# A change to a kernel

A Trainium2 kernel in Tile. Each change is traced through the code before it is run; then its result is given, and at the end why.

## The inputs

From the reference program:

~~~python
D_MODEL = 1024
BATCH = 1
SEQ = 512
DEPTH = 1
CHUNK = 64
D_BRANCH = D_MODEL // 2
D_CONV = D_BRANCH
CONV_WIDTH = 3
D_RWKV = D_BRANCH
RWKV_HEAD_DIM = 64
RWKV_HEADS = D_RWKV // RWKV_HEAD_DIM
DECAY_LORA = 64
AICL_LORA = 64
GATE_LORA = 128
MEM_LEN = 256
MEM_HEADS = 4
D_MEM = D_BRANCH
MEM_HEAD_DIM = D_MEM // MEM_HEADS
N_BRANCH = 3
D_IN_PROJ = 3 * D_CONV + 3 * D_RWKV + D_MEM
N_GROUPS = 8
EXPERTS_PER_GROUP = 8
N_EXPERTS = N_GROUPS * EXPERTS_PER_GROUP
TOP_K = 2
D_EXPERT = 512
ROUTE_BLOCK = 128
NORM_EPS = 1e-6
GN_EPS = 64e-5
kernel_name = "hybrid_conv_rwkv7_memxattn_hmoe_block"
~~~

The reference program's inputs, by name, type and shape:

~~~text
x: float32 [1, 512, 1024]
mem: float32 [1, 256, 1024]
g_mix: float32 [1, 1024]
g_mem: float32 [1, 1024]
w_in: float32 [1, 1024, 3584]
conv_w: float32 [1, 512, 3]
mu_rkv: float32 [1, 3, 512]
mu_wag: float32 [1, 3, 1024]
w_lora1: float32 [1, 1024, 64]
w_lora2: float32 [1, 64, 512]
w0: float32 [1, 512]
a_lora1: float32 [1, 1024, 64]
a_lora2: float32 [1, 64, 512]
a0: float32 [1, 512]
g_lora1: float32 [1, 1024, 128]
g_lora2: float32 [1, 128, 512]
k_k: float32 [1, 512]
k_a: float32 [1, 512]
r_k: float32 [1, 8, 64]
ln_x_w: float32 [1, 512]
ln_x_b: float32 [1, 512]
w_kv_mem: float32 [1, 1024, 1024]
w_branch: float32 [1, 3, 512, 1024]
w_gate: float32 [1, 1024, 3072]
b_gate: float32 [1, 3072]
w_o: float32 [1, 1024, 1024]
g_ffn: float32 [1, 1024]
w_router_group: float32 [1, 1024, 8]
b_router_group: float32 [1, 8]
w_router_expert: float32 [1, 1024, 64]
b_router_expert: float32 [1, 64]
w_exp_gate: float32 [1, 64, 1024, 512]
w_exp_up: float32 [1, 64, 1024, 512]
w_exp_down: float32 [1, 64, 512, 1024]
g_final: float32 [1024]
~~~

## The kernel

This version passes the check below. Parts that the changes do not touch are left out, as marked.

~~~python
from contextlib import ExitStack
from itertools import chain, islice
import concourse.bass as bass
import concourse.tile as tile
from concourse import mybir
from concourse._compat import with_exitstack
F32 = mybir.dt.float32
F32R = mybir.dt.float32r
I32 = mybir.dt.int32
U32 = mybir.dt.uint32
AF = mybir.ActivationFunctionType
OP = mybir.AluOpType
AX = mybir.AxisListType
BF = mybir.dt.bfloat16
PSUM = bass.MemoryType.PSUM
T, D, MEM = 512, 1024, 256
NT, ND = T // 128, D // 128
HD, C, NC = 64, 64, 8
DEC = 0.6065306597126334
EPS, GN_EPS = 1e-6, 64e-5
def _spans(widths):
    out, o = {}, 0
    for n, w in widths:
        out[n] = (o, o + w)
        o += w
    return out, o
_COLS = [("g_mix", 8), ("g_mem", 8), ("mu_wag", 24), ("conv_w", 12), ("mu_rkv", 12), ("w0", 4),
         ("a0", 4), ("k_k", 4), ("k_a", 4), ("r_k", 4), ("b_gate", 24), ("g_ffn", 8)]
PV, NPV = _spans(_COLS)
_CC = [("bones", 128), ("mask_e", 128), ("mask_o", 128), ("strict", 64), ("id2", 64)]
CC, NCC = _spans(_CC)
_RC = [("iota", 128), ("tri", 128), ("e64", 64), ("b16", 16)]
RC, NRC = _spans(_RC)
NG, NO = 32, 16
CAP = 64
EV, OD = slice(0, 64), slice(64, 128)
@with_exitstack
def block_kernel(ctx, tc, I, out, dbg=None):
    nc = tc.nc
    const = ctx.enter_context(tc.tile_pool(name="const", bufs=1))
    pv = const.tile([128, NPV], F32, name="pv")
    ident = const.tile([128, 128], F32, name="ident")
    sr = const.tile([128, 1], F32, name="sr")
    one = const.tile([128, 1], F32, name="one")
    nc.vector.memset(one, 1.0)
    nc.scalar.activation(sr, one, AF.Sqrt)
    def par(name, i=0, n=None):
        a, b = PV[name]
        return pv[:, a + i:(b if n is None else a + i + n)]
    def f(ap):
        return ap.bitcast(F32)
    cnt = [0]
    psum = ctx.enter_context(tc.tile_pool(name="psum", bufs=1, space=PSUM))
    pro = ctx.enter_context(ExitStack())
    keep = pro.enter_context(tc.tile_pool(name="keep", bufs=1))
    wpool = {"f": pro.enter_context(tc.tile_pool(name="wf", bufs=2))}
    def split(hi, lo, src):
        nc.scalar.activation(hi, src, AF.Copy)
        nc.vector.tensor_tensor(lo, src, f(hi), op=OP.subtract)
    def split_w(src, shape, tag="f"):
        n = 3 if tag == "f" else 2
        wh = wpool[tag].tile([128] + shape, F32R, name="wh", bufs=n)
        wl = wpool[tag].tile([128] + shape, F32R, name="wl", bufs=n)
        nc.scalar.activation(wh, src, AF.Copy)
        cnt[0] += 1
        eng = nc.gpsimd if cnt[0] % 3 else nc.vector
        eng.tensor_tensor(wl, src, f(wh), op=OP.subtract)
        return wh, wl
    def mm3(ps, wh, wl, xh, xl, nk, first=True, last=True, skip=False):
        for k in range(nk):
            for i, (w, x) in enumerate(((wh, xh), (wh, xl), (wl, xh))):
                nc.tensor.matmul(ps, w(k), x(k), start=first and k == 0 and i == 0,
                                 stop=last and k == nk - 1 and i == 2, skip_group_check=skip)
    def dense_t(ps, t, xh, xl, nk=8, tag="f", first=True, last=True, skip=False):
        for k0 in range(0, nk, 4):
            wh, wl = split_w(t[:, k0:k0 + 4], [4, 128], tag)
            mm3(ps, lambda k: wh[:, k], lambda k: wl[:, k], lambda k: xh(k0 + k), lambda k: xl(k0 + k), 4,
                first=first and k0 == 0, last=last and k0 + 4 == nk, skip=skip)
    def fetch(src, nk=8, tag="f"):
        ts = []
        for k0 in range(0, nk, 4):
            ts.append(wpool[tag].tile([128, 4, 128], F32, name="wsrc", bufs=4))
            nc.sync.dma_start(ts[-1], src[:, k0:k0 + 4])
        return ts
    def dense(ps, src, xh, xl, nk=8, tag="f", first=True, ts=None):
        for k0 in range(0, nk, 4):
            t = ts[k0 // 4] if ts else fetch(src[:, k0:k0 + 4], 4, tag)[0]
            dense_t(ps, t, lambda k: xh(k0 + k), lambda k: xl(k0 + k), 4, tag, first and k0 == 0, k0 + 4 == nk, not first)
    def acc_r(nm="pr", n=T):
        return psum.tile([128, n], F32, name=nm, bufs=2)
    z = [keep.tile([128, T], F32, name=f"z{m}") for m in range(ND)]
    keep2 = pro.enter_context(ExitStack())
    yk = keep2.enter_context(tc.tile_pool(name="yk", bufs=1))
    yr = [yk.tile([128, T], F32, name=f"yr{k}") for k in range(4)]
    hpool = pro.enter_context(ExitStack())
    wpool["r"] = hpool.enter_context(tc.tile_pool(name="wr", bufs=2))
    big = hpool.enter_context(tc.tile_pool(name="big", bufs=1))
    hh = big.tile([128, ND, T], F32R, name="hh")
    hl = big.tile([128, ND, T], F32R, name="hl")
    H1 = lambda k: hh[:, k]
    H2 = lambda k: hl[:, k]
    def rows(xs, src, *ts):
        for t in ts:
            nc.sync.dma_start(xs[:, t], src[t * 128:(t + 1) * 128])
    def norm_t(pool, xs, n, g, th, tl):
        ss = pool.tile([128, n], F32, name="ss")
        for t in range(n):
            junk = pool.tile([128, D], F32, name="junk")
# ... lines 109 to 112 left out
            nc.scalar.activation(s, s, AF.Sqrt)
            nc.vector.tensor_scalar(xs[:, t], xs[:, t], s, None, op0=OP.mult)
        nk = 4 // n
        for k0 in range(0, ND, nk):
            ps = psum.tile([128, nk, n, 128], F32, name="pr" if k0 // nk % 2 else "pt", bufs=2)
            for t in range(n):
                for k in range(nk):
                    nc.tensor.transpose(ps[:, k, t], xs[:, t, (k0 + k) * 128:(k0 + k + 1) * 128], ident)
            for k in range(k0, k0 + nk):
                pf = ps[:, k - k0].rearrange("p a b -> p (a b)")
                nc.scalar.activation(th[:, k], pf, AF.Copy, scale=par(g, k, 1))
                nc.vector.scalar_tensor_tensor(tl[:, k], pf, par(g, k, 1), f(th[:, k]), op0=OP.mult, op1=OP.subtract)
    rw = hpool.enter_context(tc.tile_pool(name="rw", bufs=1))
    cst = rw.tile([128, NCC], F32, name="cst")
    bones, mask_e, mask_o, strict, id2 = (cst[:, CC[n][0]:CC[n][1]] for n, _ in _CC)
    fil = hpool.enter_context(tc.tile_pool(name="fil", bufs=1))
    def kept(nm, o, n=4, dt=F32R):
        return [keep.tile([128, T], dt, name=f"{nm}{k}", tag=f"y{o + k}") for k in range(n)]
    ymh, yml = kept("ymh", 0), kept("yml", 4)
    with ExitStack() as attn:
        kv = attn.enter_context(tc.tile_pool(name="kv", bufs=1))
        km = kv.tile([128, 2, 4, MEM], F32R, name="km")
        vm = kv.tile([128, 2, 2, 512], F32R, name="vm")
        with tc.tile_pool(name="xin", bufs=1) as xin, tc.tile_pool(name="mem", bufs=1) as mp:
            mh = mp.tile([128, ND, MEM], F32R, name="mh")
            ml = mp.tile([128, ND, MEM], F32R, name="ml")
            xm = mp.tile([128, 2, D], F32, name="xm")
            xs = xin.tile([128, NT, D], F32, name="xs")
            rows(xm, I["mem"], 0)
            nc.scalar.dma_start(ident, I["ident"])
            rows(xm, I["mem"], 1)
            nc.scalar.dma_start(pv, I["pv"])
            wk = [fetch(I["w_k"][0], 8, "r")]
            rows(xs, I["x"], 0, 1)
# ... lines 147 to 149 left out
            for h in range(4):
                ps = acc_r("pr", MEM)
                dense(ps, I["w_k"][h], lambda k: mh[:, k], lambda k: ml[:, k], tag="r",
                      ts=wk[h] if h < 2 else None)
                split(km[:, 0, h], km[:, 1, h], ps)
            norm_t(xin, xs, NT, "g_mix", hh, hl)
            pvs = [psum.tile([128, T], F32, name=nm) for nm in ("pc", "pco")]
            for k in range(ND):
                wv = wpool["r"].tile([128, 512], F32, name="wv", tag="wsrc", bufs=4)
# ... lines 159 to 165 left out
            for m in range(2):
                split(vm[:, 0, m], vm[:, 1, m], pvs[m])
        at = attn.enter_context(tc.tile_pool(name="att", bufs=1))
        sc = 128.0 ** -0.5
        ah = at
        for h in range(4):
            q = ah.tile([128, 2, T], F32R, name="q", bufs=2)
            ps = acc_r("pr")
            dense(ps, I["w_in"][24 + h], H1, H2, tag="r")
            split(q[:, 0], q[:, 1], ps)
            P = ah.tile([128, NT, MEM], F32, name="P", bufs=2)
            st = ah.tile([128, 2, NT], F32, name="st", bufs=2)
            for t2 in range(2):
                ps = psum.tile([128, 2, MEM], F32, name="pt", bufs=2)
# ... lines 180 to 184 left out
                nc.vector.tensor_reduce(s[:, 0], ps, axis=AX.X, op=OP.max)
                nc.vector.tensor_scalar(s[:, 0], s[:, 0], -sc, None, op0=OP.mult)
                for i in range(2):
                    nc.scalar.activation(P[:, 2 * t2 + i], ps[:, i], AF.Exp, scale=sc, bias=s[:, 0, i:i + 1],
                                         accum_out=s[:, 1, i:i + 1])
                nc.vector.reciprocal(s[:, 1], s[:, 1])
                for i in range(2):
                    nc.vector.tensor_scalar(P[:, 2 * t2 + i], P[:, 2 * t2 + i], s[:, 1, i:i + 1], None, op0=OP.mult)
            PT = ah.tile([128, 2, 2, T], F32R, name="PT")
            for m in range(2):
                ps = acc_r("pr")
                for t in range(NT):
                    nc.tensor.transpose(ps[:, t * 128:(t + 1) * 128], P[:, t, m * 128:(m + 1) * 128], ident)
                split(PT[:, 0, m], PT[:, 1, m], ps)
            ps = acc_r("pr")
            hs = slice(h * 128, (h + 1) * 128)
            mm3(ps, lambda k: vm[:, 0, k, hs], lambda k: vm[:, 1, k, hs], lambda k: PT[:, 0, k], lambda k: PT[:, 1, k], 2)
            split(ymh[h], yml[h], ps)
    nc.scalar.dma_start(cst, I["cst"])
    tw = rw.tile([128, T], F32, name="tw")
    sgt = rw.tile([128, T], F32, name="sgt")
    w2 = rw.tile([128, 2, 512], F32, name="w2")
    nc.sync.dma_start(w2[0:64, 0], I["w_lora2"])
    nc.sync.dma_start(w2[64:128, 0], I["a_lora2"])
    nc.sync.dma_start(w2[:, 1], I["g_lora2"])
    with tc.tile_pool(name="lora", bufs=1) as lo:
        w1 = lo.tile([128, 8, 256], F32, name="w1")
        for nm, c0, n in (("w_lora1", 0, 64), ("a_lora1", 64, 64), ("g_lora1", 128, 128)):
            nc.sync.dma_start(w1[:, :, c0:c0 + n], I[nm].rearrange("(k p) c -> p k c", p=128))
        wq = lo.tile([128, 8, 256], F32, name="wq")
        mu = par("mu_wag").rearrange("p (i k) -> p i k", i=3)
        for i, (c0, n) in enumerate(((0, 64), (64, 64), (128, 128))):
            nc.vector.tensor_tensor(wq[:, :, c0:c0 + n], w1[:, :, c0:c0 + n],
                                    mu[:, i].unsqueeze(2).to_broadcast([128, 8, n]), op=OP.mult)
        nc.vector.tensor_tensor(w1, w1, wq, op=OP.subtract)
        for i in range(2):
            cs = slice(i * 128, (i + 1) * 128)
            ps = acc_r()
            dense_t(ps, wq[:, :, cs], H1, H2, tag="r")
            qs = lo.tile([128, 1 + T], F32, name="qs", bufs=2)
            nc.vector.memset(qs[:, 0:1], 0.0)
            nc.scalar.activation(qs[:, 1:], ps, AF.Copy)
            ps = acc_r()
            dense_t(ps, w1[:, :, cs], H1, H2, tag="r")
            if i == 0:
                nc.vector.tensor_tensor(tw, ps, qs[:, 0:T], op=OP.add)
                nc.scalar.activation(tw[0:64], tw[0:64], AF.Tanh)
            else:
                nc.vector.tensor_tensor(sgt, ps, qs[:, 0:T], op=OP.add)
                nc.scalar.activation(sgt, sgt, AF.Sigmoid)
    omu = rw.tile([128, 12], F32, name="omu")
    nc.vector.tensor_scalar(omu, par("mu_rkv"), -1.0, 1.0, op0=OP.mult, op1=OP.add)
    lnw = rw.tile([128, 4, HD], F32, name="lnw")
    lnb = rw.tile([128, 4, HD], F32, name="lnb")
    for nm, t in (("ln_x_w", lnw), ("ln_x_b", lnb)):
        v = I[nm].rearrange("o (q e j c) -> o q e j c", q=2, e=2, j=2)
        for e, rows in ((1, EV), (0, OD)):
            nc.scalar.dma_start(t[rows].rearrange("p (q j) c -> p q j c", q=2),
                                v[:, :, e].to_broadcast([64, 2, 2, HD]))
    def rwkv_pass(rp, ps_):
        AR = rp.tile([128, 2, NC, 4, C], F32, name="AR")
        E2 = rp.tile([128, 2, 2, NC, 128], F32, name="E2")
        U = rp.tile([128, 2, NC, C], F32, name="U", tag="uy")
        V = rp.tile([128, 2, 64 + T + 64], F32, name="V")
        bon = rp.tile([128, 2, NC], F32, name="bon")
        nc.vector.memset(V[:, :, 0:64], 0.0)
        nc.vector.memset(V[:, :, 64 + T:], 0.0)
        for j in range(2):
            p = 2 * ps_ + j
            def two(nm):
                t = rp.tile([128, 2, T], F32, name=nm, tag="b4", bufs=4)
                return t[:, 0], t[:, 1]
            r, kx = two("rk")
            for i, dst in ((1, kx), (0, r), (2, V[:, j, 64:64 + T])):
                ps = acc_r()
                dense(ps, I["w_in"][12 + 4 * i + p], H1, H2, tag="r")
                sh = rp.tile([128, 1 + T], F32, name="sh")
                nc.vector.memset(sh[:, 0:1], 0.0)
                nc.scalar.activation(sh[:, 1:], ps, AF.Copy, scale=par("mu_rkv", 4 * i + p, 1))
                nc.vector.scalar_tensor_tensor(dst, ps, omu[:, 4 * i + p:4 * i + p + 1], sh[:, 0:T],
                                               op0=OP.mult, op1=OP.add)
            sg, ai = two("sa")
            twh = rp.tile([128, 2, T], F32R, name="twh", tag="BK")
            split(twh[:, 0], twh[:, 1], tw)
            w2p = w2[:, 0].rearrange("p (q e j c) -> p q j e c", q=2, e=2, j=2)[:, ps_, j]
            wah, wal = split_w(w2p, [2, 64], "r")
            for rows, dst, b in ((EV, sg, "w0"), (OD, ai, "a0")):
                ps = acc_r()
                mm3(ps, lambda k: wah[rows].rearrange("p e c -> p (e c)"), lambda k: wal[rows].rearrange("p e c -> p (e c)"),
                    lambda k: twh[rows, 0], lambda k: twh[rows, 1], 1)
                nc.scalar.activation(dst, ps, AF.Sigmoid, bias=par(b, p, 1))
            cum, WI = two("cw")
            for c in range(NC):
                cs = slice(c * C, c * C + C)
                nc.vector.tensor_tensor_scan(cum[:, cs], one.to_broadcast([128, C]), sg[:, cs], 0.0, OP.mult, OP.add)
            nc.scalar.activation(WI, cum, AF.Exp, scale=-DEC)
            nc.vector.tensor_tensor(sg, cum, sg, op=OP.subtract)
            nc.scalar.activation(sg, sg, AF.Exp, scale=-DEC)
            nc.scalar.activation(cum, cum, AF.Exp, scale=DEC)
            WE, IW = sg, cum
            sq, kk = two("sk")
            nc.scalar.activation(sq, kx, AF.Square, scale=par("k_k", p, 1))
            ps = acc_r()
            nc.tensor.matmul(ps, bones, sq, start=True, stop=True)
            nc.vector.tensor_scalar(sq, ps, 1e-24, None, op0=OP.max)
            nc.vector.reciprocal(sq, sq)
            nc.scalar.activation(sq, sq, AF.Sqrt)
            nc.vector.scalar_tensor_tensor(kk, kx, par("k_k", p, 1), sq, op0=OP.mult, op1=OP.mult)
            nc.vector.tensor_scalar(sq, ai, 1.0, par("k_a", p, 1), op0=OP.subtract, op1=OP.mult)
            nc.vector.scalar_tensor_tensor(kx, sq, 1.0, kx, op0=OP.add, op1=OP.mult)
            nc.vector.tensor_tensor(ai, kk, ai, op=OP.mult)
            nc.vector.scalar_tensor_tensor(sq, r, par("r_k", p, 1), kx, op0=OP.mult, op1=OP.mult)
            pb = psum.tile([128, NC], F32, name="pr", bufs=2)
            for c in range(NC):
# ... lines 299 to 302 left out
            BK = rp.tile([128, NC, 2, C], F32, name="BK", tag="BK")
            def ch(t, rows):
                return t[rows].rearrange("p (c t) -> p c t", t=C)
            for rows, sa, sd, sr, sb, sk in ((EV, 0, 1, 2, 0, 1), (OD, 3, 2, 1, 1, 0)):
                nc.vector.scalar_tensor_tensor(AR[rows, j, :, sa], ch(kk, rows), -1.0, ch(WE, rows),
                                               op0=OP.mult, op1=OP.mult)
                nc.vector.tensor_tensor(BK[rows, :, sb], ch(ai, rows), ch(IW, rows), op=OP.mult)
                nc.vector.tensor_tensor(BK[rows, :, sk], ch(kx, rows), ch(IW, rows), op=OP.mult)
                nc.vector.tensor_tensor(AR[rows, j, :, sr], ch(r, rows), ch(WI, rows), op=OP.mult)
                nc.gpsimd.tensor_tensor(AR[rows, j, :, sd], id2[rows].unsqueeze(1).to_broadcast([64, NC, C]),
                                        ch(WI, rows)[:, :, C - 1:C].to_broadcast([64, NC, C]), op=OP.mult)
            for c2 in range(NC // 2):
                cc = slice(2 * c2, 2 * c2 + 2)
                pts = [psum.tile([128, 2, 256], F32, name="pt", bufs=2) for e in range(2)]
                for i in range(2):
                    c = 2 * c2 + i
                    for e, rows in ((0, EV), (1, OD)):
                        nc.tensor.matmul(pts[e][:, i, 0:192], BK[rows, c].rearrange("p s t -> p (s t)"),
                                         AR[rows, j, c, e:e + 3].rearrange("p s t -> p (s t)"),
                                         start=True, stop=True)
                for e, rows, krows, ca, cdr, sa, msk in ((0, EV, OD, 0, 64, 0, mask_e), (1, OD, EV, 128, 0, 3, mask_o)):
                    pt = pts[e]
                    nc.scalar.activation(U[rows, j, cc], pt[rows, :, ca:ca + 64], AF.Copy)
                    nc.vector.tensor_tensor(E2[:, j, e, cc], pt[:, :, cdr:cdr + 128],
                                            msk.unsqueeze(1).to_broadcast([128, 2, 128]), op=OP.mult)
                    nc.vector.tensor_tensor(AR[krows, j, cc, sa], pt[krows, :, ca:ca + 64],
                                            strict[krows].unsqueeze(1).to_broadcast([64, 2, C]), op=OP.mult)
        NB = 2 * NC
        Uf = U.rearrange("p j c t -> p (j c) t")
        Ub = rp.tile([128, 32, 32], F32, name="Ub", tag="b4", bufs=4)
        Xb = rp.tile([128, 32, 32], F32, name="Xb", tag="b4", bufs=4)
# ... lines 334 to 341 left out
        for s in range(31):
            n = 31 - s
            tmp = rp.tile([128, 256], F32, name="tmp")
# ... lines 345 to 348 left out
        X1 = rp.tile([128, 32, 32], F32, name="X1", tag="b4", bufs=4)
        XT = Ub
        Xt = rp.tile([128, NB, C], F32, name="Xt")
        nc.vector.transpose(XT.rearrange("p a b -> p (a b)"), Xb.rearrange("p a b -> p (a b)"))
        nc.vector.transpose(X1.rearrange("p a b -> p (a b)"), Xb.rearrange("p t k -> p k t"))
        for b in range(4):
            rows = slice(32 * b, 32 * b + 32)
            o = (b % 2) * 32
            nc.scalar.activation(Xt[rows, :, o:o + 32], XT[rows, :, 0:NB].rearrange("k t c -> k c t"), AF.Copy)
            if b % 2:
                nc.gpsimd.memset(Xt[rows, :, 0:32], 0.0)
        W2 = rp.tile([128, NB, 32], F32, name="W2", tag="b4", bufs=4)
        for e in range(2):
            r0, r1 = slice(64 * e, 64 * e + 32), slice(64 * e + 32, 64 * e + 64)
            pw = psum.tile([128, NB, 32], F32, name="pr", bufs=2)
            for c in range(NB):
                nc.tensor.matmul(pw[r1, c], Uf[r0, c, 32:64], X1[r0, :, c], start=True, stop=True)
            nc.scalar.activation(W2[r1], pw[r1], AF.Copy)
            pw = psum.tile([128, NB, 32], F32, name="pr", bufs=2)
            for c in range(NB):
                nc.tensor.matmul(pw[r0, c], W2[r1, c], Xt[r1, c, 32:64], start=True, stop=True)
            nc.scalar.activation(Xt[r0, :, 32:64], pw[r0], AF.Copy)
        Y = rp.tile([128, NC, 2, HD], F32, name="Y", tag="uy")
        bv = rp.tile([128, NC, 2, HD], F32, name="bv", tag="b4", bufs=4)
        RV = {}
        def window(w):
            pw = psum.tile([128, 2, 128], F32, name="pr", bufs=2)
            for j in range(2):
                nc.tensor.transpose(pw[:, j], V[:, j, 64 + w * C:64 + w * C + 128], ident)
            if w < NC - 1:
                RV[w + 1] = rp.tile([128, 2, 2, 2, HD], F32, name="RV", bufs=3)
                nc.scalar.activation(RV[w + 1][OD, :, 0], pw[OD, :, 0:64].unsqueeze(2).to_broadcast([64, 2, 2, HD]), AF.Copy)
            if w >= 0:
                nc.scalar.activation(RV[w][EV, :, 1], pw[EV, :, 64:128].unsqueeze(2).to_broadcast([64, 2, 2, HD]), AF.Copy)
                for rows, e in ((EV, 1), (OD, 0)):
                    nc.gpsimd.tensor_tensor(bv[rows, w], RV[w][rows, :, e, 0],
                                            bon[rows, :, w:w + 1].to_broadcast([64, 2, HD]), op=OP.mult)
        window(-1)
        window(0)
        for c in range(NC):
            R = RV[c]
            pch = psum.tile([128, 3, 2, 64], F32, name="pc")
            pco = psum.tile([128, 2, 64], F32, name="pco")
            RH = rp.tile([128, 2, HD], F32, name="RH")
            HE = ((0, EV, OD), (1, OD, EV))
            for e, rows, krows in HE:
                kr = slice(0, 128) if c else krows
                for j in range(2):
                    nc.tensor.matmul(pch[rows, 0, j], AR[kr, j, c, 3 * e], R[kr, j, e, 0], start=True, stop=True)
# ... lines 398 to 401 left out
            nc.vector.tensor_copy(R[EV, :, 0, 1], pch[EV, 1])
            nc.scalar.activation(R[OD, :, 1, 1], pch[OD, 1], AF.Copy)
            if c + 1 < NC:
                window(c + 1)
            for e, rows, _ in HE:
                for j in range(2):
                    o = pco[:, j] if e else pch[:, 2, j]
                    nc.tensor.matmul(o, E2[:, j, e, c], R[:, j, e, 1], start=True, stop=c == 0)
                    if c:
                        nc.tensor.matmul(o, AR[rows, j, c, 1:3].rearrange("p s t -> p (s t)"), R[rows, j, e, 0],
                                         start=False, stop=True)
            if c < NC - 1:
                nc.vector.tensor_copy(RV[c + 1][EV, :, 0, 0], pch[EV, 2])
                nc.scalar.activation(RV[c + 1][OD, :, 1, 0], pco[OD], AF.Copy)
            nc.vector.tensor_copy(Y[OD, c], pch[OD, 2])
            nc.scalar.activation(Y[EV, c], pco[EV], AF.Copy)
        st = rp.tile([128, 2, NC, 2], F32, name="st")
        Yq = rp.tile([128, NC, 2, HD], F32, name="Yq", tag="b4", bufs=4)
        bc = lambda a: a.unsqueeze(3).to_broadcast([128, NC, 2, HD])
        nc.vector.tensor_reduce(st[:, 0], Y, axis=AX.X, op=OP.add)
        nc.vector.tensor_scalar(st[:, 1], st[:, 0], 1.0 / HD, None, op0=OP.mult)
        nc.vector.tensor_tensor(Y, Y, bc(st[:, 1]), op=OP.subtract)
        nc.scalar.activation(Yq, Y, AF.Square)
        nc.vector.tensor_reduce(st[:, 0], Yq, axis=AX.X, op=OP.add)
        nc.vector.tensor_scalar(st[:, 1], st[:, 0], 1.0 / HD, GN_EPS, op0=OP.mult, op1=OP.add)
        nc.vector.reciprocal(st[:, 1], st[:, 1])
        nc.scalar.activation(st[:, 1], st[:, 1], AF.Sqrt)
        lw = lnw[:, 2 * ps_:2 * ps_ + 2].unsqueeze(1).to_broadcast([128, NC, 2, HD])
        lb = lnb[:, 2 * ps_:2 * ps_ + 2].unsqueeze(1).to_broadcast([128, NC, 2, HD])
        nc.gpsimd.tensor_tensor(bv, bv, lb, op=OP.add)
        nc.vector.tensor_tensor(Y, Y, bc(st[:, 1]), op=OP.mult)
        nc.vector.tensor_tensor(Y, Y, lw, op=OP.mult)
        nc.vector.tensor_tensor(Y, Y, bv, op=OP.add)
        sgh = rp.tile([128, 2, T], F32R, name="sgh", tag="BK")
        split(sgh[:, 0], sgh[:, 1], sgt)
        g2h, g2l = split_w(w2[:, 1, ps_ * 256:ps_ * 256 + 256], [256], "r")
        for i in range(2):
            m = 2 * ps_ + i
            ps = acc_r()
            ms = slice(i * 128, i * 128 + 128)
            mm3(ps, lambda k: g2h[:, ms], lambda k: g2l[:, ms], lambda k: sgh[:, 0], lambda k: sgh[:, 1], 1)
            nc.scalar.activation(yr[m], ps, AF.Copy)
        for half in range(2):
            ps = psum.tile([128, 4, 2, C], F32, name="pr", bufs=2)
            for c in range(4):
                nc.tensor.transpose(ps[:, c].rearrange("p e t -> p (e t)"),
                                    Y[:, half * 4 + c].rearrange("p j i -> p (j i)"), ident)
            for i in range(2):
                g = yr[2 * ps_ + i][:, half * 256:half * 256 + 256].rearrange("p (c t) -> p c t", t=C)
                nc.vector.tensor_tensor(g, ps[:, :, 1 - i], g, op=OP.mult)
    with tc.tile_pool(name="rp", bufs=1) as rp:
        rwkv_pass(rp, 0)
        rwkv_pass(rp, 1)
    def gate(n, m, dst):
        ps = acc_r("pf")
        dense(ps, I["w_gate"][8 * n + m], H1, H2)
        nc.scalar.activation(dst, ps, AF.Sigmoid, bias=par("b_gate", 8 * n + m, 1))
    def proj(n, m, yh, yl, g, first, eng=nc.gpsimd):
        ps = acc_r("pf")
        dense(ps, I["w_branch"][8 * n + m], lambda k: yh[k], lambda k: yl[k], 4)
        if first:
            nc.vector.tensor_tensor(g, ps, g, op=OP.mult)
        else:
            nc.vector.tensor_tensor(g, ps, g, op=OP.mult)
            eng.tensor_tensor(z[m], z[m], g, op=OP.add)
    for m in range(ND):
        gate(2, m, z[m])
    for m in range(ND):
        proj(2, m, ymh, yml, z[m], True)
    ych, ycl = kept("ych", 0), kept("ycl", 4)
    for ct in range(4):
        ps = acc_r("pf")
        dense(ps, I["w_in"][4 + ct], H1, H2)
        cu = fil.tile([128, T + 2], F32, name="cu")
        nc.vector.memset(cu[:, 0:2], 0.0)
        nc.scalar.activation(cu[:, 2:], ps, AF.Copy)
        ps = acc_r("pf")
        dense(ps, I["w_in"][8 + ct], H1, H2)
        nc.vector.tensor_tensor(cu[:, 2:], ps, cu[:, 2:], op=OP.mult)
        cv = fil.tile([128, T], F32, name="cv")
        nc.vector.tensor_scalar(cv, cu[:, 0:T], par("conv_w", ct, 1), None, op0=OP.mult)
        for i in (1, 2):
            nc.vector.scalar_tensor_tensor(cv, cu[:, i:i + T], par("conv_w", 4 * i + ct, 1), cv,
                                           op0=OP.mult, op1=OP.add)
        ps = acc_r("pf")
        dense(ps, I["w_in"][ct], H1, H2)
        nc.vector.tensor_tensor(cv, ps, cv, op=OP.mult)
        split(ych[ct], ycl[ct], cv)
    for m in range(ND):
        g = fil.tile([128, T], F32, name="g", bufs=2)
# ... lines 492 to 497 left out
    late = ctx.enter_context(tc.tile_pool(name="late", bufs=1, side="right"))
    nb = late.tile([128, 65], I32, name="nb")
    gft = late.tile([128, 8], F32, name="gft")
    nc.scalar.dma_start(gft, I["g_ffn"].rearrange("o (p k) -> p (o k)", p=128))
    rc = late.tile([128, NRC], F32, name="rc")
    nc.scalar.dma_start(rc, I["rc"])
    iota, tri, e64, b16 = (rc[:, RC[n][0]:RC[n][1]] for n, _ in _RC)
    rb = late.tile([128, 72], F32, name="rb")
    nc.scalar.dma_start(rb, I["b_r"].to_broadcast([128, 72]))
    identb = late.tile([128, 128], BF, name="identb")
    nc.vector.tensor_copy(identb, ident)
    nov = late.tile([128, NO + 1], I32, name="nov")
    sl = late.tile([128, 2, NT], F32, name="sl")
    vals = late.tile([128, 2, NT, 6], BF, name="vals")
    RING = (6, 1, 1)
    ring = [ctx.enter_context(tc.tile_pool(name="ringa", bufs=1, side="right"))]
    nload = [0]
    ready = []
    def slot(shape):
        i = nload[0] % sum(RING)
        nload[0] += 1
        return ring[0 if i < RING[0] else 1 if i < RING[0] + RING[1] else 2].tile(shape, F32, name=f"w{i}")
    def wload(src, parts=1):
        w = slot([128, 4096])
        n = 4096 // parts
        ready.append(w)
        for i in range(parts):
            nc.sync.dma_start(w[:, i * n:i * n + n], src[:, i * n:i * n + n])
            yield
    def w_in_p(w, e):
        return w[e].rearrange("(p k) c -> p (k c)", p=128)
    def group_loads(g, parts=1):
        for n in ("w_exp_gate", "w_exp_up", "w_exp_down"):
            ld = [wload(w_in_p(I[n], 2 * g + a), parts) for a in range(2)]
            yield from zip(*ld) if g == NG - 1 else chain(*ld)
    def ahead(n):
        for _ in range(n):
            next(first)
    first = chain(group_loads(0, 4), group_loads(1, 4))
    yrl = [late.tile([128, T], F32R, name="yrl0", tag="acc")]
    zl = [late.tile([128, T], F32R, name="zl0", tag="l2")]
    yrh, zh = [], []
    yp = ExitStack()
    ypool = yp.enter_context(tc.tile_pool(name="yp", bufs=1))
    for k in range(4):
        if k:
            yrl.append(yk.tile([128, T], F32R, name=f"yrl{k}", tag=f"yr{k - 1}"))
        yrh.append(ypool.tile([128, T], F32R, name=f"yrh{k}"))
        split(yrh[k], yrl[k], yr[k])
    for m in range(ND):
        proj(1, m, yrh, yrl, G1[m], False, nc.vector)
        if m:
            zl.append(keep.tile([128, T], F32R, name=f"zl{m}", tag=f"z{m - 1}"))
        zh += kept("zh", m, 1)
        split(zh[m], zl[m], z[m])
        ahead(1)
    yp.close()
    keep2.close()
    acc = late.tile([128, NT, D], F32, name="acc", tag="acc")
    xb = ctx.enter_context(tc.tile_pool(name="xb", bufs=1, side="right"))
    xb = [xb.tile([128, NT, ND, 128], BF, name=f"xb{i}") for i in range(3)]
    tp = pro.enter_context(tc.tile_pool(name="tp", bufs=2))
    wr = tp.tile([128, ND, 72], F32, name="wr", bufs=1)
    nc.scalar.dma_start(wr, I["w_r"])
    nc.vector.tensor_tensor(wr, wr, par("g_ffn").unsqueeze(2).to_broadcast([128, ND, 72]), op=OP.mult)
    sqs = tp.tile([128, T], F32, name="sqs", bufs=1)
    lg = psum.tile([128, NT, 80], F32, name="lg", tag="pc")
    for m in range(ND):
        xs = wpool["f"].tile([128, NT, 128], F32, name="xs", tag="wsrc", bufs=4)
        nc.sync.dma_start(xs, I["x"].rearrange("(t p) d -> p t d", p=128)[:, :, m * 128:m * 128 + 128])
        ps = acc_r("pf")
        for t in range(NT):
            nc.tensor.matmul(ps[:, t * 128:(t + 1) * 128], xs[:, t], ident, is_transpose=True,
                             start=t == 0, stop=False, skip_group_check=True)
        dense(ps, I["w_o"][m], lambda k: zh[k], lambda k: zl[k], first=False)
        ahead(2)
        x2t = tp.tile([128, T], F32, name="x2t")
        nc.scalar.activation(x2t, ps, AF.Copy)
        sq = sqs if m == 0 else tp.tile([128, T], F32, name="sq")
        nc.scalar.activation(sq, ps, AF.Square)
        if m == 1:
            sr = tp.tile([128, 1], F32, name="sr", bufs=1)
# ... lines 580 to 585 left out
        if m >= ND - 2:
            s = sqs if m == ND - 2 else sq
            for t in range(NT):
                nc.tensor.matmul(lg[:, t, 72:73], s[:, t * 128:(t + 1) * 128], one, start=False,
                                 stop=m == ND - 1 and t == NT - 1, skip_group_check=True)
        pt = acc_r("pr")
        for t in range(NT):
            nc.tensor.transpose(pt[:, t * 128:(t + 1) * 128], x2t[:, t * 128:(t + 1) * 128], ident)
        nc.scalar.activation(acc[:, :, m * 128:m * 128 + 128], pt.rearrange("p (t c) -> p t c", t=NT), AF.Copy)
        ptv = pt.rearrange("p (t q k) -> p t k q", t=NT, k=ND)
        xv = [x[:, :, :, 16 * m:16 * m + 16] for x in xb]
        d = tp.tile([128, NT, ND, 16], F32, name="d", bufs=1)
        nc.scalar.activation(xv[0], ptv, AF.Copy)
        nc.vector.tensor_tensor(d, ptv, xv[0], op=OP.subtract)
        nc.scalar.activation(xv[1], d, AF.Copy)
        nc.gpsimd.tensor_tensor(xv[2], d, xv[1], op=OP.subtract)
    pro.close()
    mo = ctx.enter_context(tc.tile_pool(name="mo", bufs=1))
    lat = ExitStack()
    lp = lat.enter_context(tc.tile_pool(name="lat", bufs=1))
    ring.append(ctx.enter_context(tc.tile_pool(name="ringb", bufs=1, side="right")))
    ahead(4)
    V = nc.vector
    rs = lp.tile([128, NT], F32, name="rs")
# ... lines 610 to 612 left out
    L = lp.tile([128, NT, 72], F32, name="L")
    for t in range(NT):
        V.scalar_tensor_tensor(L[:, t], lg[:, t, 0:72], rs[:, t:t + 1], rb, op0=OP.mult, op1=OP.add)
    def small(nm, *shape, dt=F32):
        return lp.tile([128] + list(shape), dt, name=nm)
    def last(a, n):
        return a.unsqueeze(len(a.shape)).to_broadcast(list(a.shape) + [n])
    def top(nm, x, n):
        v = small(nm + "v", NT, 8)
        i = small(nm + "i", NT, 8, dt=U32)
        for t in range(NT):
            V.max(v[:, t], x[:, t, 0:n])
        for t in range(NT):
            V.max_index(i[:, t], v[:, t], x[:, t, 0:n])
        return v, i
    eight = iota[:, 0:8].unsqueeze(1).to_broadcast([128, NT, 8])
    gv, gi = top("g", L, 8)
    off = small("off", NT, 8)
    V.tensor_tensor(off, eight, gi[:, :, 0:1].to_broadcast([128, NT, 8]), op=OP.not_equal)
    E = small("E", NT, 64)
# ... lines 633 to 635 left out
    O = small("O", 2, NT, 64, dt=BF)
# ... lines 637 to 639 left out
    A = small("A", NT, 64, dt=BF)
# ... lines 641 to 645 left out
    pos = psum.tile([128, NT + 1, 64], F32, name="pos", tag="pco")
    for t in (NT, 0, 1, 2, 3):
        for u in range(min(t + 1, NT)):
            nc.tensor.matmul(pos[:, t], trib if u == t else oneb, A[:, u], start=u == 0, stop=u == min(t, NT - 1))
    comb = small("comb", 2, NT)
    eg = small("eg", NT, 8)
    V.tensor_tensor(eg, L[:, :, 0:8], gv[:, :, 0:1].to_broadcast([128, NT, 8]), op=OP.subtract)
    nc.scalar.activation(eg, eg, AF.Exp)
    p2 = small("p2", NT)
    V.tensor_tensor(p2, ev[:, :, 1], ev[:, :, 0], op=OP.subtract)
    nc.scalar.activation(p2, p2, AF.Exp)
    sg_ = small("sgs", NT)
# ... lines 658 to 665 left out
    for j in range(3):
        V.tensor_copy(vv[:, :, :, :, j], d)
        if j < 2:
            V.tensor_tensor(d, d, vv[:, :, :, :, j], op=OP.subtract)
    ci = small("ci", 64, dt=I32)
    nc.gpsimd.memset(nb[:, 0:1], 0)
    m64 = small("m64", 1)
    nc.gpsimd.memset(m64, -float(CAP))
    ge = small("ge", 64)
    V.tensor_scalar(ci, pos[:, NT], float(127 - CAP), None, op0=OP.add)
    V.tensor_scalar(nb[:, 1:], ci, -128, None, op0=OP.bitwise_and)
    V.tensor_tensor_scan(ge, m64.to_broadcast([128, 64]), nb[:, 0:64], float(NG * 128), OP.add, OP.add)
    pe = small("pe", NT, 64)
# ... lines 679 to 683 left out
    Os = mo.tile([128, 2, NT, 64], F32, name="Os", tag="ht", bufs=2)
# ... lines 685 to 687 left out
    ring.append(ctx.enter_context(tc.tile_pool(name="ringc", bufs=1)))
    oe = late.tile([128, 2, NT, 128], BF, name="oe", tag="l2")
    iotab = iota.unsqueeze(1).to_broadcast([128, NT, 128])
    def select(at, base):
        oT = mo.tile([128, NT, 128], BF, name="oT", bufs=2)
        sg = mo.tile([128, 2, NT], F32, name="sg", bufs=2)
        V.tensor_scalar(sg, at, base, None, op0=OP.subtract)
        for i in range(2):
            V.tensor_tensor(oe[:, i], iotab, last(sg[:, i], 128), op=OP.is_equal)
        V.tensor_tensor(oT, oe[:, 0], oe[:, 1], op=OP.add)
        xgt = mo.tile([128, ND, 128], F32, name="xgt", bufs=2)
        for k4 in range(0, ND, 4):
            ps = psum.tile([128, 4, 128], F32, name="pt", bufs=2)
# ... lines 701 to 706 left out
        ps = psum.tile([128, 6], F32, name="pf", bufs=2)
# ... lines 708 to 710 left out
        wr = mo.tile([128, 2], F32, name="wr", bufs=2)
        V.tensor_reduce(wr, ps.rearrange("p (c j) -> p c j", j=3), axis=AX.X, op=OP.add)
        oh = mo.tile([128, T], F32R, name="oh", bufs=2)
        ps = acc_r("pf")
        for t in range(NT):
            nc.tensor.matmul(ps[:, t * 128:(t + 1) * 128], oT[:, t], identb, start=True, stop=True)
        nc.scalar.activation(oh, ps, AF.Copy)
        return xgt, wr[:, 0:1], wr[:, 1:2], oh
    def norm(t, gfin):
        o = slot([128, D])
        s = mo.tile([128, 1], F32, name="s", bufs=4)
# ... lines 722 to 725 left out
        if t < 1:
            nc.scalar.activation(o, acc[:, t], AF.Copy, scale=s)
            nc.gpsimd.tensor_tensor(o, o, gfin, op=OP.mult)
        for n in range(2):
# ... lines 730 to 733 left out
    def mlp(sel, wg, wu, wd, rows, gfin=None):
        xgt, wcol, rcol, oh = sel
        pg, pu = (psum.tile([128, 512], F32, name=nm) for nm in ("pc", "pco"))
        for ps, w in ((pg, wg), (pu, wu)):
# ... lines 738 to 741 left out
        hid = mo.tile([128, 512], F32, name="hid", bufs=2)
        nc.scalar.activation(hid, pg, AF.Silu, scale=rcol)
        nc.vector.scalar_tensor_tensor(hid, pu, rcol, hid, op0=OP.mult, op1=OP.mult)
        ht = mo.tile([128, 4, 128], F32, name="ht", bufs=2)
        ps = psum.tile([128, 4, 128], F32, name="pt", bufs=2)
        for k in range(4):
            nc.tensor.transpose(ps[:, k], hid.rearrange("s (p k) -> s k p", k=4)[:, k], ident)
        nc.scalar.activation(ht, ps, AF.Copy)
        if gfin is not None:
            sr = mo.tile([128, 1], F32, name="sr")
            nc.scalar.activation(sr, hid[:, 0:1], AF.Square)
            nc.scalar.activation(sr, sr, AF.Sqrt)
        py = [psum.tile([128, 512], F32, name="pr", bufs=2) for n in range(2)]
# ... lines 755 to 760 left out
        for n in range(2):
            yh = mo.tile([128, 512], F32R, name="yh", bufs=2)
            yl = mo.tile([128, 512], F32R, name="yl", bufs=2)
            nc.scalar.activation(yh, py[n], AF.Copy, scale=wcol)
            nc.vector.scalar_tensor_tensor(yl, py[n], wcol, f(yh), op0=OP.mult, op1=OP.subtract)
            ys.append((yh, yl))
        for t in range(NT):
            for n, (yh, yl) in enumerate(ys):
# ... lines 769 to 772 left out
                nc.vector.tensor_tensor(a, a, pm, op=OP.add)
            if gfin is not None:
                norm(t, gfin)
    def overflow():
        n_over = nc.values_load(nov[0:1, NO:NO + 1], min_val=0, max_val=NO)
        at = mo.tile([128, 2, NT], F32, name="at")
        V.tensor_scalar(at, sl, 128.0 * NG, None, op0=OP.subtract)
        with tc.For_i(0, n_over, 1):
            e = nc.values_load(nov[0:1, 0:1], engines=[mybir.EngineType.SP], min_val=0, max_val=63)
# ... lines 782 to 786 left out
            nload[0] -= 3
            V.tensor_scalar(at, at, 128.0, None, op0=OP.subtract)
            sh = mo.tile([128, NO], I32, name="sh")
            V.tensor_copy(sh[:, 0:NO - 1], nov[:, 1:NO])
            V.tensor_copy(nov[:, 0:NO - 1], sh[:, 0:NO - 1])
    HALF = (slice(0, 64), slice(64, 128))
    for g in range(NG):
        loads = () if g == 0 else first if g == 1 else group_loads(g, 4 if g == NG - 1 else 1)
        if g == NG // 2:
            loads = list(islice(loads, 5)) and loads
# ... lines 797 to 802 left out
        w, ready[:6] = ready[:6], []
        mlp(select(sl, 128.0 * g), w[0:2], w[2:4], w[4:6], HALF, gfin if g == NG - 1 else None)
        if g == 0:
            bs = mo.tile([128, 65], F32, name="bs", tag="oh", bufs=2)
            nof = mo.tile([128, NO + 1], F32, name="nof")
            V.tensor_tensor_scan(bs, one.to_broadcast([128, 65]), nb, 0.0, OP.mult, OP.add)
            V.tensor_scalar(bs, bs, 1.0 / 128, None, op0=OP.mult)
            for h in range(0, NO, 8):
                be = mo.tile([128, 8, 64], F32, name="be", tag="yl", bufs=2)
                V.tensor_tensor(be, bs[:, 1:65].unsqueeze(1).to_broadcast([128, 8, 64]), last(b16[:, h:h + 8], 64), op=OP.is_le)
                V.tensor_reduce(nof[:, h:h + 8], be, axis=AX.X, op=OP.add)
            V.tensor_scalar(nof[:, 0:NO], nof[:, 0:NO], 63.0, None, op0=OP.min)
            V.tensor_copy(nof[:, NO:NO + 1], bs[:, 64:65])
            V.tensor_copy(nov, nof)
def _tiles(w):
    import numpy as np
    k, n = w.shape[0] // 128, w.shape[1] // 128
    return np.ascontiguousarray(w.reshape(k, 128, n, 128).transpose(2, 1, 0, 3))
def _pack(inp):
    import numpy as np
    def nat(v):
        return v.reshape(-1, 128).T
    def pair(v):
        return v.reshape(-1, 2, 2, 2, 64).transpose(0, 1, 3, 2, 4).reshape(-1, 128).T
# ... lines 827 to 854 left out
_WHOLE = ("x", "mem", "w_lora1", "w_lora2", "a_lora1", "a_lora2", "g_lora1", "g_lora2", "ln_x_w", "ln_x_b", "g_ffn",
# ... lines 856 to 877 left out
def kernel(**inputs):
# ... lines 879 to 882 left out
    for n, a in host_arrays(inputs).items():
        arrays[f"in_{n}_dram"] = a
        aps[n] = nc.dram_tensor(f"in_{n}_dram", a.shape, mybir.dt.from_np(a.dtype), kind="ExternalInput").ap()
    out = nc.dram_tensor("out_0_dram", (1, T, D), F32, kind="ExternalOutput").ap()
# ... lines 887 to 891 left out
~~~

## The check

Each version is built for the chip and then run in the instruction-level simulator with its race detector on. The run must end, and the outputs must be finite and agree with the reference within bounds. A version can fail by a data race, a semaphore race, a deadlock, NaN or inf, wrong values, a read of memory that it has not written, or a refusal by the build. The simulator fills memory that was never written with NaN and refuses most reads of bytes that still belong to an earlier tile. Tile gives a tile its slot at its first write; tiles of one tag take their slots in the order in which the code first writes them, while other ready work may be reordered; a deadlock over slots is found when the kernel is built. The race detector takes semaphore waits and drains, with what follows from them, as order. Queue order serves between TensorE's matmuls and transposes, except in the row-tile case below; on another engine it does not order a compute instruction's write after an earlier compute instruction's read, whatever the distance. It also counts as data races, when nothing orders them, two engines on one PSUM bank and 32-partition quadrant, reads included; two matmuls from different row tiles of one tiling mode into one bank and quadrant; and two Pool instructions in which different Q7 cores both read or both write the same 16 partitions, the cores being counted from each operand's start partition. A wait on an engine's compute instruction covers its earlier compute instructions. Most reads of SBUF or PSUM bytes last written under another tensor's name are refused, padding included.

## Change 1, to the kernel above

~~~diff
--- before.py
+++ after.py
@@ -126,6 +126,11 @@
     cst = rw.tile([128, NCC], F32, name="cst")
     bones, mask_e, mask_o, strict, id2 = (cst[:, CC[n][0]:CC[n][1]] for n, _ in _CC)
     fil = hpool.enter_context(tc.tile_pool(name="fil", bufs=1))
+    hpv = rw.tile([128, NPV], F32, name="hpv")
+    nc.vector.tensor_scalar(hpv, pv, 0.5, None, op0=OP.mult)
+    def half(name, i):
+        a = PV[name][0] + i
+        return hpv[:, a:a + 1]
     def kept(nm, o, n=4, dt=F32R):
         return [keep.tile([128, T], dt, name=f"{nm}{k}", tag=f"y{o + k}") for k in range(n)]
     ymh, yml = kept("ymh", 0), kept("yml", 4)
@@ -231,7 +236,8 @@
                 nc.scalar.activation(tw[0:64], tw[0:64], AF.Tanh)
             else:
                 nc.vector.tensor_tensor(sgt, ps, qs[:, 0:T], op=OP.add)
-                nc.scalar.activation(sgt, sgt, AF.Sigmoid)
+                nc.scalar.activation(sgt, sgt, AF.Tanh, scale=0.5)
+                nc.vector.tensor_scalar(sgt, sgt, 0.5, 0.5, op0=OP.mult, op1=OP.add)
     omu = rw.tile([128, 12], F32, name="omu")
     nc.vector.tensor_scalar(omu, par("mu_rkv"), -1.0, 1.0, op0=OP.mult, op1=OP.add)
     lnw = rw.tile([128, 4, HD], F32, name="lnw")
@@ -263,7 +269,8 @@
                 nc.scalar.activation(sh[:, 1:], ps, AF.Copy, scale=par("mu_rkv", 4 * i + p, 1))
                 nc.vector.scalar_tensor_tensor(dst, ps, omu[:, 4 * i + p:4 * i + p + 1], sh[:, 0:T],
                                                op0=OP.mult, op1=OP.add)
-            sg, ai = two("sa")
+            sa = rp.tile([128, 2, T], F32, name="sa", tag="b4", bufs=4)
+            sg, ai = sa[:, 0], sa[:, 1]
             twh = rp.tile([128, 2, T], F32R, name="twh", tag="BK")
             split(twh[:, 0], twh[:, 1], tw)
             w2p = w2[:, 0].rearrange("p (q e j c) -> p q j e c", q=2, e=2, j=2)[:, ps_, j]
@@ -272,7 +279,8 @@
                 ps = acc_r()
                 mm3(ps, lambda k: wah[rows].rearrange("p e c -> p (e c)"), lambda k: wal[rows].rearrange("p e c -> p (e c)"),
                     lambda k: twh[rows, 0], lambda k: twh[rows, 1], 1)
-                nc.scalar.activation(dst, ps, AF.Sigmoid, bias=par(b, p, 1))
+                nc.scalar.activation(dst, ps, AF.Tanh, scale=0.5, bias=half(b, p))
+            nc.vector.tensor_scalar(sa, sa, 0.5, 0.5, op0=OP.mult, op1=OP.add)
             cum, WI = two("cw")
             for c in range(NC):
                 cs = slice(c * C, c * C + C)
@@ -441,13 +449,13 @@
             ms = slice(i * 128, i * 128 + 128)
             mm3(ps, lambda k: g2h[:, ms], lambda k: g2l[:, ms], lambda k: sgh[:, 0], lambda k: sgh[:, 1], 1)
             nc.scalar.activation(yr[m], ps, AF.Copy)
-        for half in range(2):
+        for hf in range(2):
             ps = psum.tile([128, 4, 2, C], F32, name="pr", bufs=2)
             for c in range(4):
                 nc.tensor.transpose(ps[:, c].rearrange("p e t -> p (e t)"),
-                                    Y[:, half * 4 + c].rearrange("p j i -> p (j i)"), ident)
+                                    Y[:, hf * 4 + c].rearrange("p j i -> p (j i)"), ident)
             for i in range(2):
-                g = yr[2 * ps_ + i][:, half * 256:half * 256 + 256].rearrange("p (c t) -> p c t", t=C)
+                g = yr[2 * ps_ + i][:, hf * 256:hf * 256 + 256].rearrange("p (c t) -> p c t", t=C)
                 nc.vector.tensor_tensor(g, ps[:, :, 1 - i], g, op=OP.mult)
     with tc.tile_pool(name="rp", bufs=1) as rp:
         rwkv_pass(rp, 0)
@@ -455,14 +463,12 @@
     def gate(n, m, dst):
         ps = acc_r("pf")
         dense(ps, I["w_gate"][8 * n + m], H1, H2)
-        nc.scalar.activation(dst, ps, AF.Sigmoid, bias=par("b_gate", 8 * n + m, 1))
+        nc.scalar.activation(dst, ps, AF.Tanh, scale=0.5, bias=half("b_gate", 8 * n + m))
     def proj(n, m, yh, yl, g, first, eng=nc.gpsimd):
         ps = acc_r("pf")
         dense(ps, I["w_branch"][8 * n + m], lambda k: yh[k], lambda k: yl[k], 4)
-        if first:
-            nc.vector.tensor_tensor(g, ps, g, op=OP.mult)
-        else:
-            nc.vector.tensor_tensor(g, ps, g, op=OP.mult)
+        nc.vector.scalar_tensor_tensor(g, g, 1.0, ps, op0=OP.add, op1=OP.mult)
+        if not first:
             eng.tensor_tensor(z[m], z[m], g, op=OP.add)
     for m in range(ND):
         gate(2, m, z[m])
@@ -549,7 +555,8 @@
         if m:
             zl.append(keep.tile([128, T], F32R, name=f"zl{m}", tag=f"z{m - 1}"))
         zh += kept("zh", m, 1)
-        split(zh[m], zl[m], z[m])
+        nc.scalar.activation(zh[m], z[m], AF.Copy, scale=0.5)
+        nc.vector.scalar_tensor_tensor(zl[m], z[m], 0.5, f(zh[m]), op0=OP.mult, op1=OP.subtract)
         ahead(1)
     yp.close()
     keep2.close()
~~~

### Trace

1. The diff, hunk by hunk.
   - Hunk 1 adds `hpv` (`[128, NPV]` F32, pool `rw`, own tag), fills it with `nc.vector.tensor_scalar(hpv, pv, 0.5, ...)` right after the `fil` pool is opened, and defines `half(name, i)`.
   - Hunk 2 replaces the Sigmoid on `sgt` with Tanh at scale 0.5 and a VectorE affine in place.
   - Hunk 3 names the `sa` tile (tag `b4`, 4 buffers) instead of `two("sa")`.
   - Hunk 4 replaces the two Sigmoids by Tanh with bias `half(b, p)`, then one affine over `sa`.
   - Hunk 5 renames the loop variable `half` to `hf`.
   - Hunk 6 makes the gates Tanh and `proj` compute `(g + 1) * ps`.
   - Hunk 7 splits `z[m]` with a factor 0.5.

2. Size and shape of `hpv`. `_COLS` sums as 8+8+24+12+12 = 64, then five fours give 84, then 24 and 8 give 116. `hpv` is 116 columns, 464 bytes per partition, the same shape as `pv`. Growth is small. The operation is a single-source VectorE op, SBUF to SBUF, both F32, with an immediate: legal.

3. Who writes `pv` before `hpv` reads it? `pv = const.tile([128, NPV], F32, name="pv")` only names the tile. The lines executed from there to hunk 1 include the tiles `ident`, `sr` and `one`, `nc.vector.memset(one, 1.0)`, `nc.scalar.activation(sr, one, AF.Sqrt)`, pool openings, function definitions, the tiles `z`, `yr`, `hh`, `hl`, `cst`, and the `bones...` slices. None of the lines in between writes `pv`. The omitted lines 109 to 112 lie in the body of `norm_t`, which is only defined there and not called until later.

4. Where is `pv` written? The printed write is `nc.scalar.dma_start(pv, I["pv"])`, inside `with ExitStack() as attn:`, after `rows(xm, I["mem"], 1)`. That line comes after hunk 1 in program order. Trips by hand: instruction issue for `hpv` occurs with zero writes to `pv` recorded; the load follows after `rows(xm, I["mem"], 0)`, the `ident` load and the second `rows`.

5. Could the automatic ordering still put the load first? Dependencies are tracked from access history in the order in which the code makes them. At the `hpv` instruction, the history of `pv` holds no write, so there is no read-after-write edge. The later DMA instead is a write after that read, which makes the load wait for the `hpv` read. Reordering of ready work therefore cannot rescue it: the edge points the wrong way. The other users of `pv` (such as `par("mu_wag")`, `par("mu_rkv")`, the norm gains) come after the load and are unaffected.

6. What does the read return? No DMA or memset has touched these bytes, and `const` is the first pool opened, so no earlier tile left data there. The simulator fills unwritten memory with NaN. The tile also takes its slot only at its first write, and here the first access is a read. Either way it is a read of memory never written. If let through, `hpv` is NaN in all 116 columns and reaches `half("w0", p)`, `half("a0", p)` and `half("b_gate", ...)`, so NaN would follow in `sg`, `ai` and every gate. The read itself comes first.

7. Hunk 2. `sigmoid(x) = 0.5 * tanh(x/2) + 0.5`, and ScalarE computes `func(scale * in + bias)`, per the Trainium skill's ScalarE page. `sgt` is written by VectorE, then ScalarE, then VectorE, all on one tile in SBUF, so tracked edges order each pair. Closed.

8. Hunks 3 and 4. Previously `two("sa")` made a `[128, 2, T]` F32 tile under `b4` with 4 buffers; the new line makes the same tile at the same place in the `b4` sequence, so slot rotation does not change. The Tanh with `scale=0.5` and bias halved gives `tanh((ps + b)/2)`, which is the right argument once `hpv` holds half of `pv`. Both halves `sa[:, 0]` and `sa[:, 1]` are written before the affine over the whole tile, and the scan reading `sg` follows it. `ps` is the sole PSUM operand of the ScalarE op. No new fault.

9. Hunk 5. Does the name `half` inside `rwkv_pass` still resolve to the function? The old `for half in range(2)` would have made it a local of `rwkv_pass`, so `half(b, p)` would have failed as an unbound local. The rename to `hf` covers the loop, the `Y` index and both bounds of the `yr` slice. The later `HALF` is a different name. Closed by those renamed lines.

10. Hunk 6. With t = tanh(x/2), a gate tile holds t, and `(t + 1) * ps` equals twice `sigmoid(x) * ps`. `scalar_tensor_tensor(g, g, 1.0, ps, op0=OP.add, op1=OP.mult)` takes one SBUF and one PSUM tensor; the Trainium skill's PSUM page allows VectorE at most one PSUM tensor input, so this is legal. For n = 2, `z[m]` becomes doubled directly; for the other branches the doubled `g` is added to `z[m]`. The printed branch-1 call uses `G1[m]`; lines 492 to 497, which hold the branch-0 calls and the making of `G1`, are left out and are not guessed at.

11. Hunk 7. `zh = 0.5 z` rounded to F32R and `zl = 0.5 z - zh` undo the factor of two. For m = 0 `zl` is `zl0` in `late`; for m = 1 it takes tag `z0`, whose tile was last read in trip 0; for m = 7 it takes `z6`. Each trip reads `z[m]`, not the slot being overwritten. That matches the release order of the tags and closes.

12. Weighing. The algebra of hunks 2 to 7, the tags and the operand rules hold on the printed lines. The `hpv` line of hunk 1 reads `pv` ahead of its load on every schedule, because the only dependency makes the load wait for that read. It is among the earliest VectorE instructions, so it is met before any NaN reaches an output. The forecast is a failure by a read of never-written memory, with NaN as its consequence if the read were let through.

Verdict before the run: it reads memory that it has not written, or goes out of bounds (chance of passing: 3 in 100).

### Result

The version read memory that it had not written, or went out of bounds.

~~~text
RuntimeError: Attempt to read data for sbuf tensor pv_58 (id: 6) accessed memory that's uninitialized
~~~

## Trying a fix

Steps 3 to 6 found this: tensor `pv_58` (id: 6) is the `pv` tile, which the early `hpv` line reads before any write. The repair must put that read after `nc.scalar.dma_start(pv, I["pv"])`; beside the `cst` load it still precedes every call that uses `half`.

~~~diff
--- before.py
+++ after.py
@@ -128,5 +128,4 @@
     fil = hpool.enter_context(tc.tile_pool(name="fil", bufs=1))
     hpv = rw.tile([128, NPV], F32, name="hpv")
-    nc.vector.tensor_scalar(hpv, pv, 0.5, None, op0=OP.mult)
     def half(name, i):
         a = PV[name][0] + i
@@ -207,4 +206,5 @@
             split(ymh[h], yml[h], ps)
     nc.scalar.dma_start(cst, I["cst"])
+    nc.vector.tensor_scalar(hpv, pv, 0.5, None, op0=OP.mult)
     tw = rw.tile([128, T], F32, name="tw")
     sgt = rw.tile([128, T], F32, name="sgt")
~~~

The multiply now follows the load in program order, so Tile makes it wait for the written `pv`, and `hpv` is written before `rwkv_pass` and `gate` use it. The added tile takes 464 bytes per partition, as before. Remaining risks are the left-out branch-0 lines, which must use the doubled products consistently, and small changes in sigmoid rounding that could move a routing choice. The printed algebra balances, so a pass is likely. Chance of passing: 87 in 100.

The patched version passed the check.

The pass confirms that placing the multiply after the `pv` load removes the refusal, and that the left-out lines accept the doubled products within the check's bounds; the patched version was not run on a chip. The patch cures the fault and gives up no part of the change. The line could also stand directly after `nc.scalar.dma_start(pv, I["pv"])`. The two hunks were tested only together.

## Why change 1 failed

The deciding rule is that Tile builds its dependencies from the accesses as the code makes them, so a load that comes later in the code can only be ordered after the read. The simulator's refusal of unwritten memory then shows it. Before the change, the printed instructions that use `pv` follow its load.

A chip would be harmed too: by the code's order `hpv` would hold half of whatever those bytes contained, and the decay, `ai` and gate biases would be wrong (not run).

The trace in hindsight. Steps 3 to 5 decided it and hold; step 6 follows them to the refusal. The recount of `hpv` at 116 columns and 464 bytes agrees with `_COLS`. Step 10 left the branch-0 lines unseen and did not guess. The patched version keeps the Tanh algebra, the `sa` tile and the 0.5 split, so the check accepts them.

To carry over. When a change adds a read of a tile, such as one for a derived constant, find the line that first writes the bytes it reads, and check that it comes earlier in the code than the new read; Tile cannot order a read after a write that the code makes later.
